# A change to a kernel

A Trainium2 kernel in Tile. Each change is traced through the code before it is run; then its result is given, and at the end why.

## The inputs

From the reference program:

~~~python
D_MODEL = 1024
BATCH = 1
SEQ = 512
DEPTH = 1
N_HEADS = 8
HEAD_DIM = 64
ATTN_WIDTH = N_HEADS * HEAD_DIM
MOBA_BLOCK = 256
MOBA_TOPK = 3
Q_BLOCK = 128
POOL_WINDOWS = (2, 4, 8, 16)
N_POOL_GROUPS = 4
POOL_WIDTH = D_MODEL // 2
POOL_GROUP = POOL_WIDTH // N_POOL_GROUPS
N_BUCKETS = 32
MAX_DISTANCE = 128
D_FF = 2816
CONV_WIDTH = 3
N_BRANCHES = 2
ALPHA = (2.0 * DEPTH) ** 0.25
BETA = (8.0 * DEPTH) ** -0.25
LN_EPS = 1e-5
IN_COLS = 3 * ATTN_WIDTH + POOL_WIDTH + N_BRANCHES * D_MODEL
NEG = -1e30
kernel_name = "hybrid_moba_pool_gated_deepnorm"
_drawn_inputs = setup_inputs
def setup_inputs(seed: int = 0) -> dict:
    key = jax.random.key(seed)
    ks = jax.random.split(key, 20)
    f32 = jnp.float32
    nrm = lambda k, shape, s: jax.random.normal(k, shape, f32) * s
    x = jax.random.normal(ks[0], (BATCH, SEQ, D_MODEL), f32)
    w_in = nrm(ks[1], (DEPTH, D_MODEL, IN_COLS), D_MODEL ** -0.5)
    col_scale = jnp.ones((IN_COLS,), f32).at[2 * ATTN_WIDTH:3 * ATTN_WIDTH].set(BETA)
    w_in = w_in * col_scale
    rel_bias = nrm(ks[2], (N_HEADS, N_BUCKETS), 0.5)
    w_pool_group = nrm(ks[3], (DEPTH, N_POOL_GROUPS, POOL_GROUP, POOL_GROUP), POOL_GROUP ** -0.5)
    pool_scale = 1.0 + nrm(ks[4], (DEPTH, POOL_WIDTH), 0.02)
    w_branch_attn = nrm(ks[5], (DEPTH, ATTN_WIDTH, D_MODEL), ATTN_WIDTH ** -0.5 * BETA)
    w_branch_pool = nrm(ks[6], (DEPTH, POOL_WIDTH, D_MODEL), POOL_WIDTH ** -0.5 * BETA)
    w_out = nrm(ks[7], (DEPTH, D_MODEL, D_MODEL), D_MODEL ** -0.5 * BETA)
    ln1_g = 1.0 + nrm(ks[8], (DEPTH, D_MODEL), 0.02)
    ln1_b = nrm(ks[9], (DEPTH, D_MODEL), 0.02)
    w_ffn_in = nrm(ks[10], (DEPTH, D_MODEL, 2 * D_FF), D_MODEL ** -0.5)
    conv_w = nrm(ks[11], (DEPTH, CONV_WIDTH, D_FF), CONV_WIDTH ** -0.5)
    conv_b = nrm(ks[12], (DEPTH, D_FF), 0.01)
    w_ffn_out = nrm(ks[13], (DEPTH, D_FF, D_MODEL), D_FF ** -0.5 * BETA)
    ln2_g = 1.0 + nrm(ks[14], (DEPTH, D_MODEL), 0.02)
    ln2_b = nrm(ks[15], (DEPTH, D_MODEL), 0.02)
    return {"x": x, "w_in": w_in, "rel_bias": rel_bias, "w_pool_group": w_pool_group,
            "pool_scale": pool_scale, "w_branch_attn": w_branch_attn, "w_branch_pool": w_branch_pool,
            "w_out": w_out, "ln1_g": ln1_g, "ln1_b": ln1_b, "w_ffn_in": w_ffn_in,
            "conv_w": conv_w, "conv_b": conv_b, "w_ffn_out": w_ffn_out,
            "ln2_g": ln2_g, "ln2_b": ln2_b}
def setup_inputs(seed=0):
    import zlib
    import numpy as np
    out = dict(_drawn_inputs(seed))
    spreads = {}
    factors = {'rel_bias': 8.0,
     'pool_scale': 25.232,
     'w_branch_attn': 3.195,
     'ln1_g': 2.857,
     'ln1_b': 2.706,
     'conv_b': 22.808,
     'ln2_g': 8.253,
     'ln2_b': 8.231}
    for name, (base, spread) in spreads.items():
        noise = np.random.default_rng([zlib.crc32(name.encode()), seed]).standard_normal(out[name].shape)
        drawn = base * np.exp(spread * noise) if base else spread * noise
        out[name] = __import__('jax').numpy.asarray(drawn.astype(out[name].dtype))
    for name, factor in factors.items():
        out[name] = (out[name] * factor).astype(out[name].dtype)
    return out
~~~

## The kernel

This version passes the check below. Lines that stand in the diff are not repeated here, as marked.

~~~python
import math
from contextlib import ExitStack
import concourse.bass as bass
import concourse.tile as tile
from concourse import mybir
from concourse._compat import with_exitstack
F32 = mybir.dt.float32
F32R = mybir.dt.float32r
AF = mybir.ActivationFunctionType
ALU = mybir.AluOpType
PSUM = bass.MemoryType.PSUM
P = 128
S = 512
D = 1024
KT = D // P
NT = S // P
H = 8
DH = 64
DFF = 2816
NF = DFF // P
POOL_WINDOWS = (2, 4, 8, 16)
N_BUCKETS = 32
MAX_DISTANCE = 128
ALPHA = 2.0 ** 0.25
EPS = 1e-5
NEG = -1e30
# ... lines 27 to 35 stand in the diff
    actp = ExitStack()
    act = actp.enter_context(tc.tile_pool(name="act", bufs=1, side="right"))
# ... lines 38 to 85 stand in the diff
        (wh, wl), (ah, al) = w, a
# ... lines 87 to 114 stand in the diff
    nc.gpsimd.memset(ident, 1.0)
# ... lines 116 to 221 stand in the diff
            nc.scalar.activation(pp[:, offs[i]:offs[i] + n], pp[:, offs[i]:offs[i] + n], AF.Exp,
                                 bias=nm[:, i:i + 1], accum_out=rs[:, i:i + 1])
        nc.vector.reciprocal(rs, rs)
        for i in range(NT):
# ... lines 226 to 299 stand in the diff
        nc.gpsimd.dma_start(xs[:, i, :], x[i * P:(i + 1) * P, :])
    def ln_rows(r):
# ... lines 302 to 317 stand in the diff
        nc.scalar.activation(r, mv[:, i, 1:2], AF.Sqrt, bias=eps_t)
        nc.vector.reciprocal(r, r)
        nc.vector.tensor_scalar(mv[:, i, 1:2], mv[:, i, 1:2], EPS, None, op0=ALU.add)
# ... lines 321 to 368 stand in the diff
        y = hw.tile([P, S], F32, tag="y", name=f"y{j}", bufs=3)
        nc.scalar.activation(y, a, AF.Identity, bias=cvp[:, j, 3:4], scale=cvp[:, j, 2:3])
        nc.vector.scalar_tensor_tensor(y[:, 1:], a[:, :S - 1], cvp[:, j, 1:2], y[:, 1:], op0=ALU.mult, op1=ALU.add)
        nc.vector.scalar_tensor_tensor(y[:, 2:], a[:, :S - 2], cvp[:, j, 0:1], y[:, 2:], op0=ALU.mult, op1=ALU.add)
        nc.scalar.activation(y, y, AF.Gelu)
        nc.vector.tensor_tensor(y, y, u, op=ALU.mult)
# ... lines 375 to 432 stand in the diff
                                 * (N_BUCKETS - max_exact) + 1e-9).astype(np.int64)
    return np.where(n < max_exact, n, np.minimum(large, N_BUCKETS - 1))
def kernel(x, w_in, rel_bias, w_pool_group, pool_scale, w_branch_attn, w_branch_pool, w_out, ln1_g, ln1_b,
           w_ffn_in, conv_w, conv_b, w_ffn_out, ln2_g, ln2_b):
    import numpy as np
    import concourse.bacc as bacc
    from concourse.bass_utils import run_bass_kernel_spmd
# ... lines 440 to 451 stand in the diff
    fi = np.asarray(w_ffn_in)[0]
    fi = np.stack([fi[:, :DFF].reshape(D, NF, P), fi[:, DFF:].reshape(D, NF, P)], axis=2).reshape(D, 2 * DFF)
    fo = np.asarray(w_ffn_out)[0]
# ... lines 455 to 470 stand in the diff
                   .reshape(4, NF, P).transpose(2, 1, 0)),
        "w_fo": c(fo.reshape(NF // 2, 2, P, 2, 512).transpose(3, 0, 2, 1, 4)).reshape(2, NF // 2, P, D),
    }
    nc = bacc.Bacc("TRN2", target_bir_lowering=False, num_devices=1)
# ... lines 475 to 481 stand in the diff
~~~

## The check

Each version is built for the chip and then run in the instruction-level simulator with its race detector on. The run must end, and the outputs must be finite and agree with the reference within bounds. A version can fail by a data race, a semaphore race, a deadlock, NaN or inf, wrong values, a read of memory that it has not written, or a refusal by the build. The simulator fills memory that was never written with NaN and refuses most reads of bytes that still belong to an earlier tile. Tile gives a tile its slot at its first write; tiles of one tag take their slots in the order in which the code first writes them, while other ready work may be reordered; a deadlock over slots is found when the kernel is built. The race detector takes semaphore waits and drains, with what follows from them, as order. Queue order serves between TensorE's matmuls and transposes, except in the row-tile case below; on another engine it does not order a compute instruction's write after an earlier compute instruction's read, whatever the distance. It also counts as data races, when nothing orders them, two engines on one PSUM bank and 32-partition quadrant, reads included; two matmuls from different row tiles of one tiling mode into one bank and quadrant; and two Pool instructions in which different Q7 cores both read or both write the same 16 partitions, the cores being counted from each operand's start partition. A wait on an engine's compute instruction covers its earlier compute instructions. Most reads of SBUF or PSUM bytes last written under another tensor's name are refused, padding included.

## Change 1, to the kernel above

~~~diff
--- before.py
+++ after.py
@@ -27,9 +27,16 @@
 STRIP = 640
 PAD = 16
 LEAD = 3
+RING = 5
+TMP = 4
+WARM = 6
+NKEEP = 12
+NLATE = 4
+NH = 2
+TAIL = 3
 @with_exitstack
-def layer_kernel(ctx: ExitStack, tc: tile.TileContext, xT, x, w_qkv, w_pg, relT, onehot, invcnt, w_group,
-                 pscale, w_br, w_out, ln1c, lnr, w_fi, convp, w_fo, out):
+def layer_kernel(ctx: ExitStack, tc: tile.TileContext, xT, x, w_v, w_c, rel_bias, invcnt, w_group,
+                 pscale, w_br, w_out, lnr, w_fi, convp, w_fo, out):
     nc = tc.nc
     const = ctx.enter_context(tc.tile_pool(name="const", bufs=1))
     wp = ctx.enter_context(tc.tile_pool(name="wp", bufs=1))
@@ -38,48 +45,51 @@
     ps = ctx.enter_context(tc.tile_pool(name="ps", bufs=8, space=PSUM))
     dram = ctx.enter_context(tc.tile_pool(name="dram", bufs=1, space=bass.MemoryType.DRAM))
     def bank(name):
-        return ps.tile([P, 512], F32, tag="ps", name=name)
+        return ps.tile([P, S], F32, tag="ps", name=name)
     def flip(v):
         (pst, pn), (_, n) = v.ap
         return bass.AP(tensor=v.tensor, offset=v.offset + P - 1, ap=[[pst, pn], [P, n // P], [-1, P]])
     def split(hi, lo, src):
         nc.scalar.activation(hi, src, AF.Copy)
         nc.vector.tensor_tensor(lo, src, hi.bitcast(F32), op=ALU.subtract)
-    chunks = []
-    for g in range(3):
-        for c in range(4):
-            chunks.append(w_qkv[g, c])
-    PG0 = len(chunks)
-    for j in range(20):
-        chunks.append(w_pg[j])
+    pairs = S // P
+    order = [("q", 0), ("k", 0), ("p", 0), ("p", 1)]
+    spare = [("p", 2), ("p", 3)] + [("g", 8 * g + f) for f in range(KT) for g in range(2)]
+    for p in range(1, pairs):
+        order += [("q", p), ("k", p), spare.pop(0), spare.pop(0)]
+    order += spare
+    first = {"q": 0, "k": 4, "p": 8, "g": 12}
+    chunks = [w_v[c] for c in range(4)]
+    C0 = len(chunks)
+    chunks += [w_c[first[n] + j] for n, j in order]
     BR0 = len(chunks)
-    for f in range(KT):
-        chunks.append(w_br[f])
+    chunks += [w_br[f] for f in range(KT)]
     WO0 = len(chunks)
-    for k in range(KT):
-        chunks.append(w_out[k * P:(k + 1) * P, :])
+    chunks += [w_out[k * P:(k + 1) * P, :] for k in range(KT)]
     FI0 = len(chunks)
-    for j in range(2 * NF):
-        chunks.append(w_fi[j])
+    chunks += [w_fi[j] for j in range(2 * NF)]
     FO0 = len(chunks)
-    for n in range(2):
-        for c in range(NF // 2):
-            chunks.append(w_fo[n, c])
+    chunks += [w_fo[n, c] for n in range(2) for c in range(NF // 2)]
     ready = {}
-    state = {"next": 0}
-    def fetch():
+    state = {"next": 0, "limit": WO0 - 1}
+    def fetch(pool=None):
         i = state["next"]
-        if i >= len(chunks):
-            return
         state["next"] = i + 1
         raw = wp.tile([P, D], F32, tag="wraw", name=f"wraw{i}", bufs=3)
-        nc.sync.dma_start(raw, chunks[i])
-        hi = wp.tile([P, D], F32R, tag="whi", name=f"whi{i}", bufs=5)
-        lo = wp.tile([P, D], F32R, tag="wlo", name=f"wlo{i}", bufs=5)
-        split(hi, lo, raw)
+        if pool is None:
+            hi = wp.tile([P, D], F32R, tag="whi", name=f"whi{i}", bufs=RING)
+            lo = wp.tile([P, D], F32R, tag="wlo", name=f"wlo{i}", bufs=RING)
+        else:
+            hi = pool.tile([P, D], F32R, name=f"whi{i}")
+            lo = pool.tile([P, D], F32R, name=f"wlo{i}")
+        parts = 2 if i == 0 else 1
+        for c in range(parts):
+            sl = slice(c * (D // parts), (c + 1) * (D // parts))
+            nc.sync.dma_start(raw[:, sl], chunks[i][:, sl])
+            split(hi[:, sl], lo[:, sl], raw[:, sl])
         ready[i] = (hi, lo)
     def weights(i):
-        while state["next"] <= min(i + LEAD, len(chunks) - 1):
+        while state["next"] <= min(i + LEAD, state["limit"]):
             fetch()
         return ready[i]
     def mm3(out_, w, a, start, stop):
@@ -87,28 +97,31 @@
         nc.tensor.matmul(out_, wh, ah, start=start, stop=False)
         nc.tensor.matmul(out_, wh, al, start=False, stop=False)
         nc.tensor.matmul(out_, wl, ah, start=False, stop=stop)
-    actT_hi = act.tile([P, KT, S], F32R, tag="actT_hi", name="xT_hi")
-    actT_lo = act.tile([P, KT, S], F32R, tag="actT_lo", name="xT_lo")
+    def split3(v, a):
+        return tuple(t.rearrange("p (a c) -> p a c", a=a) for t in v)
+    xT_hi = act.tile([P, KT, S], F32R, tag="actT_hi", name="xT_hi")
+    xT_lo = act.tile([P, KT, S], F32R, tag="actT_lo", name="xT_lo")
+    keepp = ExitStack()
+    keep = keepp.enter_context(tc.tile_pool(name="keep", bufs=1))
     attn = ExitStack()
-    ap = attn.enter_context(tc.tile_pool(name="ap", bufs=1))
     aw = attn.enter_context(tc.tile_pool(name="aw", bufs=2))
+    warm = const.tile([P, S], mybir.dt.bfloat16, name="warm")
+    nc.vector.memset(warm, 0.0)
+    wb_ = bank("warm_ps")
+    for i in range(WARM):
+        nc.tensor.matmul(wb_, warm[:, :P], warm, start=True, stop=True)
     for kt in range(KT):
-        xr = aw.tile([P, S], F32, tag="tmp", name=f"xr{kt}", bufs=6)
-        nc.scalar.dma_start(xr, xT[kt * P:(kt + 1) * P, :])
-        split(actT_hi[:, kt, :], actT_lo[:, kt, :], xr)
+        xr = aw.tile([P, S], F32, tag="tmp", name=f"xr{kt}", bufs=TMP)
+        (nc.scalar if kt < 2 else nc.sync).dma_start(xr, xT[kt * P:(kt + 1) * P, :])
+        split(xT_hi[:, kt, :], xT_lo[:, kt, :], xr)
         if kt % 2 == 0:
-            weights(kt // 2)
-    rel = ap.tile([33, H], F32, name="rel")
-    oh = aw.tile([33, STRIP], F32, tag="pp", name="oh")
-    nc.vector.memset(rel[32:33, :], 1.0)
-    nc.gpsimd.dma_start(rel[0:32, :], relT)
-    nc.gpsimd.dma_start(oh, onehot)
-    cinv = ap.tile([P, PAD], F32, name="cinv")
+            fetch()
+    rel = const.tile([H, N_BUCKETS], F32, name="rel")
+    nc.gpsimd.dma_start(rel, rel_bias)
+    cinv = const.tile([P, PAD], F32, name="cinv")
     nc.gpsimd.dma_start(cinv, bass.AP(tensor=invcnt.tensor, offset=invcnt.offset, ap=[[0, P], [1, PAD]]))
-    psc = ap.tile([P, 4], F32, name="psc")
+    psc = const.tile([P, 4], F32, name="psc")
     nc.gpsimd.dma_start(psc, pscale)
-    ln1t = const.tile([P, 2, KT], F32, name="ln1t")
-    nc.gpsimd.dma_start(ln1t, ln1c)
     cvp = const.tile([P, NF, 4], F32, name="cvp")
     nc.gpsimd.dma_start(cvp, convp)
     ident = const.tile([P, P], F32, name="ident")
@@ -116,106 +129,134 @@
     nc.gpsimd.affine_select(ident, ident, pattern=[[-1, P]], base=0, channel_multiplier=1,
                             compare_op=ALU.is_equal, fill=0.0)
     eps_t = const.tile([P, 1], F32, name="eps_t")
-    nc.vector.memset(eps_t, EPS)
-    wg_raw = aw.tile([P, 4, P], F32, tag="tmp", name="wg_raw", bufs=6)
+    nc.gpsimd.memset(eps_t, EPS)
+    wg_raw = aw.tile([P, 4, P], F32, tag="strip", name="wg_raw", bufs=3)
     nc.gpsimd.dma_start(wg_raw, w_group)
-    wg_hi = ap.tile([P, 4, P], F32R, name="wg_hi")
-    wg_lo = ap.tile([P, 4, P], F32R, name="wg_lo")
+    wg_hi = aw.tile([P, 4, P], F32R, name="wg_hi", bufs=1)
+    wg_lo = aw.tile([P, 4, P], F32R, name="wg_lo", bufs=1)
+    split(wg_hi, wg_lo, wg_raw)
     F_d = dram.tile([H, STRIP], F32, name="F_d")
-    F_sb = aw.tile([H, STRIP], F32, tag="pp", name="F_sb")
-    for n in range(2):
-        fb = bank(f"fb{n}")
-        nc.tensor.matmul(fb[:H, :STRIP // 2], rel, oh[:, n * (STRIP // 2):(n + 1) * (STRIP // 2)],
-                         start=True, stop=True)
-        nc.vector.tensor_copy(F_sb[:, n * (STRIP // 2):(n + 1) * (STRIP // 2)], fb[:H, :STRIP // 2])
+    F_sb = aw.tile([H, STRIP], F32, tag="pp", name="F_sb", bufs=3)
+    nc.gpsimd.memset(F_sb[:, S:], NEG)
+    lo_ = 0
+    for b, n in _bucket_runs():
+        e = F_sb[:, S - lo_ - n:S - lo_]
+        (pst, pn), _ = rel.ap
+        nc.gpsimd.tensor_copy(e, bass.AP(tensor=rel.tensor, offset=rel.offset + b, ap=[[pst, pn], [0, n]]))
+        lo_ += n
     nc.gpsimd.dma_start(F_d, F_sb)
     strips = {}
     def load_strip(h):
-        strips[h] = aw.tile([P, S], F32, tag="strip", name=f"strip{h}", bufs=2)
-        nc.sync.dma_start(strips[h], bass.AP(tensor=F_d.tensor, offset=F_d.offset + h * STRIP,
-                                             ap=[[1, P], [1, S]]))
+        strips[h] = aw.tile([P, S], F32, tag="strip", name=f"strip{h}", bufs=3)
+        nc.gpsimd.dma_start(strips[h], bass.AP(tensor=F_d.tensor, offset=F_d.offset + h * STRIP,
+                                               ap=[[1, P], [1, S]]))
     load_strip(0)
     load_strip(1)
-    qT = aw.tile([P, 4, S], F32, tag="qkv", name="qT", bufs=3)
-    kTt = aw.tile([P, 4, S], F32, tag="qkv", name="kTt", bufs=3)
-    vv = aw.tile([P, NT, H * DH], F32, tag="qkv", name="vv", bufs=3)
-    for g in range(3):
-        bs = [bank(f"b{g}_{j}") for j in range(4)]
-        for kt in range(KT):
-            wh, wl = weights(4 * g + kt // 2)
-            wh = wh.rearrange("p (a c) -> p a c", a=2)[:, kt % 2, :]
-            wl = wl.rearrange("p (a c) -> p a c", a=2)[:, kt % 2, :]
-            for j in range(4):
-                if g < 2:
-                    mm3(bs[j], (wh[:, j * P:(j + 1) * P], wl[:, j * P:(j + 1) * P]),
-                        (actT_hi[:, kt, :], actT_lo[:, kt, :]), kt == 0, kt == KT - 1)
-                else:
-                    mm3(bs[j], (actT_hi[:, kt, j * P:(j + 1) * P], actT_lo[:, kt, j * P:(j + 1) * P]),
-                        (wh, wl), kt == 0, kt == KT - 1)
-        for j in range(4):
-            if g == 0:
-                nc.scalar.activation(flip(qT[:, j, :]), bs[j], AF.Copy, scale=DH ** -0.5)
-            elif g == 1:
-                nc.vector.tensor_copy(kTt[:, j, :], bs[j])
-            else:
+    vv = aw.tile([P, NT, H * DH], F32, name="vv", bufs=1)
+    bs = [bank(f"v{j}") for j in range(NT)]
+    for kt in range(KT):
+        wh, wl = split3(weights(kt // 2), 2)
+        wh, wl = wh[:, kt % 2, :], wl[:, kt % 2, :]
+        xs_ = [(xT_hi[:, kt, j * P:(j + 1) * P], xT_lo[:, kt, j * P:(j + 1) * P]) for j in range(NT)]
+        last = kt == KT - 1
+        if last:
+            for j in range(NT):
+                mm3(bs[j], xs_[j], (wh, wl), False, True)
                 nc.scalar.activation(vv[:, j, :], bs[j], AF.Copy)
-    split(wg_hi, wg_lo, wg_raw)
-    gates = ap.tile([P, 16, S], F32, name="gates")
-    zT = ap.tile([P, 4, S], F32, name="zT")
-    oT_hi = ap.tile([P, 4, S], F32R, name="oT_hi")
-    oT_lo = ap.tile([P, 4, S], F32R, name="oT_lo")
+        else:
+            for n, (a, b) in enumerate(((0, 0), (1, 0), (0, 1))):
+                for j in range(NT):
+                    nc.tensor.matmul(bs[j], xs_[j][a], (wh, wl)[b], start=kt == 0 and n == 0, stop=False)
+    gates = keep.tile([P, NKEEP, S], F32, name="gates")
+    zT = keep.tile([P, 4, S], F32, name="zT")
+    oT = keep.tile([P, 4, S], F32, name="oT")
+    gslot = {}
     dif = {}
-    def pg_tile(j):
-        wh, wl = weights(PG0 + j)
-        wh = wh.rearrange("p (a c) -> p a c", a=KT)
-        wl = wl.rearrange("p (a c) -> p a c", a=KT)
-        b = bank(f"pg{j}")
-        for kt in range(KT):
-            mm3(b, (wh[:, kt, :], wl[:, kt, :]), (actT_hi[:, kt, :], actT_lo[:, kt, :]), kt == 0, kt == KT - 1)
-        if j >= 4:
-            nc.vector.tensor_copy(gates[:, j - 4, :], b)
-            return
+    Q1 = {}
+    K1 = {}
+    KL = {}
+    def q_done(p, b):
+        for e in range(2):
+            own, oth = slice(e * DH, (e + 1) * DH), slice((1 - e) * DH, (2 - e) * DH)
+            t = aw.tile([P, S], F32R, tag="q1", name=f"q1_{2 * p + e}", bufs=4)
+            nc.scalar.activation(flip(t[own, :]), b[own, :], AF.Copy, scale=DH ** -0.5)
+            nc.vector.scalar_tensor_tensor(flip(t[oth, :]), b[own, :], DH ** -0.5, flip(t[own, :]).bitcast(F32),
+                                           op0=ALU.mult, op1=ALU.subtract)
+            Q1[2 * p + e] = t
+    def k_done(p, b):
+        kl = aw.tile([P, S], F32R, tag="kl", name=f"kl_{p}", bufs=2)
+        for e in range(2):
+            own, oth = slice(e * DH, (e + 1) * DH), slice((1 - e) * DH, (2 - e) * DH)
+            t = aw.tile([P, S], F32R, tag="k1", name=f"k1_{2 * p + e}", bufs=4)
+            nc.scalar.activation(t[own, :], b[own, :], AF.Copy)
+            nc.scalar.activation(t[oth, :], b[own, :], AF.Copy)
+            nc.vector.tensor_tensor(kl[own, :], b[own, :], t[own, :].bitcast(F32), op=ALU.subtract)
+            K1[2 * p + e] = t
+        KL[p] = kl
+    def pool_in(j, b):
         w = POOL_WINDOWS[j]
-        pt = aw.tile([P, PAD + S], F32, tag="tmp", name=f"pt{j}", bufs=6)
+        pt = aw.tile([P, PAD + S], F32, tag="tmp", name=f"pt{j}", bufs=TMP)
         nc.gpsimd.memset(pt[:, :PAD], 0.0)
         nc.scalar.activation(pt[:, PAD:], b, AF.Copy)
         cur, sh = pt, 1
         while sh < w:
-            nxt = aw.tile([P, PAD + S], F32, tag="tmp", name=f"pw{j}_{sh}", bufs=6)
-            lo_ = 2 * sh - 1
-            nc.gpsimd.tensor_tensor(nxt[:, lo_:], cur[:, lo_:], cur[:, lo_ - sh:PAD + S - sh], op=ALU.add)
+            nxt = aw.tile([P, PAD + S], F32, tag="tmp", name=f"pw{j}_{sh}", bufs=TMP)
+            o = 2 * sh - 1
+            nc.gpsimd.tensor_tensor(nxt[:, o:], cur[:, o:], cur[:, o - sh:PAD + S - sh], op=ALU.add)
             cur, sh = nxt, 2 * sh
-        d = aw.tile([P, S], F32, tag="tmp", name=f"dif{j}", bufs=6)
+        d = aw.tile([P, S], F32, tag="tmp", name=f"dif{j}", bufs=TMP)
         nc.vector.scalar_tensor_tensor(d, cur[:, PAD:], 1.0 / w, pt[:, PAD:], op0=ALU.mult, op1=ALU.subtract)
         nc.vector.tensor_tensor(d[:, :w - 1], cur[:, PAD:PAD + w - 1], cinv[:, :w - 1], op=ALU.mult)
         nc.vector.tensor_tensor(d[:, :w - 1], d[:, :w - 1], pt[:, PAD:PAD + w - 1], op=ALU.subtract)
-        dh = aw.tile([P, S], F32R, tag="difh", name=f"difh{j}", bufs=1)
-        dl = aw.tile([P, S], F32R, tag="difl", name=f"difl{j}", bufs=1)
+        dh = aw.tile([P, S], F32R, tag="difh", name=f"difh{j}", bufs=2)
+        dl = aw.tile([P, S], F32R, tag="difl", name=f"difl{j}", bufs=2)
         split(dh, dl, d)
         dif[j] = (dh, dl)
     def pool_out(j):
         b = bank(f"zb{j}")
         mm3(b, (wg_hi[:, j, :], wg_lo[:, j, :]), dif[j], True, True)
         nc.scalar.activation(zT[:, j, :], b, AF.Copy, scale=psc[:, j:j + 1])
+    def in_tile(n):
+        kind, j = order[n]
+        wh, wl = split3(weights(C0 + n), KT)
+        b = bank(f"{kind}{j}")
+        for kt in range(KT):
+            mm3(b, (wh[:, kt, :], wl[:, kt, :]), (xT_hi[:, kt, :], xT_lo[:, kt, :]), kt == 0, kt == KT - 1)
+        if kind == "q":
+            q_done(j, b)
+        elif kind == "k":
+            k_done(j, b)
+        elif kind == "p":
+            pool_in(j, b)
+        elif len(gslot) < NKEEP:
+            gslot[j] = gates[:, len(gslot), :]
+            nc.vector.tensor_copy(gslot[j], b)
+        else:
+            gslot[j] = late[:, len(gslot) - NKEEP, :]
+            nc.scalar.activation(gslot[j], b, AF.Sigmoid)
+    Ps = {}
     PTs = {}
-    Ps = {}
-    ob = {}
+    offs = [0, P, 3 * P, 6 * P]
     def scores(h):
         if h + 2 < H:
             load_strip(h + 2)
-        hp, r0 = h // 2, DH * (h % 2)
+        p, e = h // 2, h % 2
+        own = slice(e * DH, (e + 1) * DH)
         nm = aw.tile([P, NT], F32, tag="nm", name=f"nm{h}")
         rs = aw.tile([P, NT], F32, tag="rs", name=f"rs{h}")
-        pp = aw.tile([P, 10 * P], F32, tag="pp", name=f"pp{h}", bufs=2)
-        offs = [0, P, 3 * P, 6 * P]
+        pp = aw.tile([P, 10 * P], F32, tag="pp", name=f"pp{h}", bufs=3)
+        b01 = bank(f"sc{h}_01")
+        dst = [b01[:, :2 * P], b01[:, 2 * P:], bank(f"sc{h}_2")[:, :3 * P], bank(f"sc{h}_3")]
+        for i in range(NT):
+            n = max(2, i + 1) * P
+            q = slice(i * P, (i + 1) * P)
+            nc.tensor.matmul(dst[i], Q1[h][:, q], K1[h][:, :n], start=True, stop=False)
+            nc.tensor.matmul(dst[i], Q1[h][own, q], KL[p][own, :n], start=False, stop=True)
         for i in range(NT):
             n = (i + 1) * P
-            b = bank(f"sc{h}_{i}")
-            nc.tensor.matmul(b[:, :n], qT[r0:r0 + DH, hp, i * P:(i + 1) * P], kTt[r0:r0 + DH, hp, :n],
-                             start=True, stop=True)
-            nc.vector.tensor_tensor_reduce(out=pp[:, offs[i]:offs[i] + n], in0=b[:, :n], in1=strips[h][:, S - n:],
-                                           scale=1.0, scalar=-3.0e38, op0=ALU.add, op1=ALU.max,
-                                           accum_out=nm[:, i:i + 1])
+            nc.vector.tensor_tensor_reduce(out=pp[:, offs[i]:offs[i] + n], in0=dst[i][:, :n],
+                                           in1=strips[h][:, S - n:], scale=1.0, scalar=-3.0e38,
+                                           op0=ALU.add, op1=ALU.max, accum_out=nm[:, i:i + 1])
         nc.vector.tensor_scalar(nm, nm, -1.0, None, op0=ALU.mult)
         for i in range(NT):
             n = (i + 1) * P
@@ -226,74 +267,92 @@
             n = (i + 1) * P
             nc.gpsimd.tensor_scalar(pp[:, offs[i]:offs[i] + n], pp[:, offs[i]:offs[i] + n], rs[:, i:i + 1], 1.0,
                                     op0=ALU.mult, op1=ALU.mult)
-        Ps[h] = (pp, offs)
+        Ps[h] = pp
+    toff = {0: 0, 1: S, 3: S + 3 * P, 2: 2 * S}
     def trans(h):
-        pp, offs = Ps[h]
-        PT = aw.tile([P, NT, S], F32, tag="PT", name=f"PT{h}", bufs=1)
+        pp = Ps[h]
+        PT = aw.tile([P, 10 * P], F32, tag="PT", name=f"PT{h}", bufs=2)
+        bk = [bank(f"tr{h}_{n}") for n in range(3)]
+        for kb in (0, 1, 3, 2):
+            o = toff[kb]
+            for i in range(kb, NT):
+                c = o + (i - kb) * P
+                nc.tensor.transpose(bk[c // S][:, c % S:c % S + P], pp[:, offs[i] + kb * P:offs[i] + (kb + 1) * P],
+                                    ident)
+        nc.scalar.activation(PT[:, :S], flip(bk[0]), AF.Copy)
+        nc.vector.tensor_copy(PT[:, S:2 * S], flip(bk[1]))
+        nc.vector.tensor_copy(PT[:, 2 * S:], flip(bk[2][:, :2 * P]))
+        PTs[h] = PT
+    def pv(p):
+        b = bank(f"ob{p}")
         for kb in range(NT):
-            b = bank(f"tr{h}_{kb}")
-            for i in range(kb, NT):
-                nc.tensor.transpose(b[:, i * P:(i + 1) * P], pp[:, offs[i] + kb * P:offs[i] + (kb + 1) * P], ident)
-            if kb % 2 == 0:
-                nc.vector.tensor_copy(PT[:, kb, kb * P:], flip(b[:, kb * P:]))
-            else:
-                nc.scalar.activation(PT[:, kb, kb * P:], flip(b[:, kb * P:]), AF.Copy)
-        PTs[h] = PT
-    def pv(h):
-        hp, r0 = h // 2, DH * (h % 2)
-        if h % 2 == 0:
-            ob[hp] = bank(f"ob{hp}")
-        b = ob[hp]
-        for kb in range(NT):
-            nc.tensor.matmul(b[r0:r0 + DH, kb * P:], vv[:, kb, h * DH:(h + 1) * DH], PTs[h][:, kb, kb * P:],
-                             start=kb == 0, stop=kb == NT - 1)
-        if h % 2 == 1:
-            split(oT_hi[:, hp, :], oT_lo[:, hp, :], b)
-    order = list(range(20))
-    def bg(n):
+            n = (NT - kb) * P
+            for e in range(2):
+                h = 2 * p + e
+                nc.tensor.matmul(b[e * DH:(e + 1) * DH, kb * P:], vv[:, kb, h * DH:(h + 1) * DH],
+                                 PTs[h][:, toff[kb]:toff[kb] + n], start=kb == 0, stop=kb == NT - 1)
+        nc.scalar.activation(oT[:, p, :], b, AF.Copy)
+    todo = list(range(len(order)))
+    due = []
+    def bg(n=1):
         for _ in range(n):
-            if order:
-                pg_tile(order.pop(0))
-    scores(0)
-    bg(2)
-    for h in range(1, H):
-        scores(h)
-        bg(1)
-        trans(h - 1)
-        bg(1)
-        pv(h - 1)
-        if 1 <= h <= 4:
-            pool_out(h - 1)
-    bg(2)
-    trans(H - 1)
-    bg(1)
-    pv(H - 1)
-    bg(20)
-    zT_hi = aw.tile([P, 4, S], F32R, tag="qkv", name="zT_hi", bufs=3)
-    zT_lo = aw.tile([P, 4, S], F32R, tag="qkv", name="zT_lo", bufs=3)
+            if len(todo) > NLATE:
+                t = todo.pop(0)
+                in_tile(t)
+                if due and due[0][0] <= t - 2:
+                    pool_out(due.pop(0)[1])
+                if order[t][0] == "p":
+                    due.append((t, order[t][1]))
+    bg(3)
+    for p in range(pairs):
+        scores(2 * p)
+        bg()
+        scores(2 * p + 1)
+        bg()
+        trans(2 * p)
+        bg()
+        trans(2 * p + 1)
+        bg()
+        pv(p)
+    bg(len(todo))
+    attn.close()
+    bra = ExitStack()
+    bp = bra.enter_context(tc.tile_pool(name="bp", bufs=1, reuse_waits="tile"))
+    late = bp.tile([P, NLATE, S], F32, name="late")
+    zT_hi = bp.tile([P, 4, S], F32R, name="zT_hi")
+    zT_lo = bp.tile([P, 4, S], F32R, name="zT_lo")
+    oT_hi = bp.tile([P, 4, S], F32R, name="oT_hi")
+    oT_lo = bp.tile([P, 4, S], F32R, name="oT_lo")
     for k in range(4):
         split(zT_hi[:, k, :], zT_lo[:, k, :], zT[:, k, :])
+    for k in range(4):
+        split(oT_hi[:, k, :], oT_lo[:, k, :], oT[:, k, :])
+    while todo:
+        in_tile(todo.pop(0))
     mx_hi = act.tile([P, KT, S], F32R, tag="actT_hi", name="mx_hi")
     mx_lo = act.tile([P, KT, S], F32R, tag="actT_lo", name="mx_lo")
+    ext = actp.enter_context(tc.tile_pool(name="ext", bufs=1, side="right"))
     for f in range(KT):
-        wh, wl = weights(BR0 + f)
-        wh = wh.rearrange("p (a c) -> p a c", a=KT)
-        wl = wl.rearrange("p (a c) -> p a c", a=KT)
+        if f == KT - LEAD:
+            state["limit"] = WO0 + RING - 1
+        wh, wl = split3(weights(BR0 + f), KT)
         for g in range(2):
-            nc.scalar.activation(gates[:, 8 * g + f, :], gates[:, 8 * g + f, :], AF.Sigmoid)
+            if gslot[8 * g + f].tensor is gates.tensor:
+                nc.scalar.activation(gslot[8 * g + f], gslot[8 * g + f], AF.Sigmoid)
         m = []
         for br in (1, 0):
             b = bank(f"br{f}_{br}")
             for k in range(4):
                 src = (zT_hi[:, k, :], zT_lo[:, k, :]) if br else (oT_hi[:, k, :], oT_lo[:, k, :])
                 mm3(b, (wh[:, 4 * br + k, :], wl[:, 4 * br + k, :]), src, k == 0, k == 3)
-            t = aw.tile([P, S], F32, tag="tmp", name=f"m{f}_{br}", bufs=6)
-            nc.vector.tensor_tensor(t, gates[:, 8 * br + f, :], b, op=ALU.mult)
+            t = bp.tile([P, S], F32, tag="m", name=f"m{f}_{br}", bufs=4)
+            nc.vector.tensor_tensor(t, gslot[8 * br + f], b, op=ALU.mult)
             m.append(t)
-        mt = aw.tile([P, S], F32, tag="tmp", name=f"mt{f}", bufs=6)
+        mt = bp.tile([P, S], F32, tag="mt", name=f"mt{f}", bufs=2)
         nc.gpsimd.tensor_tensor(mt, m[1], m[0], op=ALU.add)
         split(mx_hi[:, f, :], mx_lo[:, f, :], mt)
-    attn.close()
+    bra.close()
+    keepp.close()
     hw = ctx.enter_context(tc.tile_pool(name="hw", bufs=1, reuse_waits="tile"))
     xs = hw.tile([P, NT, D], F32, name="xs")
     for i in range(NT):
@@ -302,16 +361,17 @@
         t = hw.tile([P, 2, D], F32, tag="lnb", name=f"lnb{r}")
         nc.gpsimd.dma_start(t, bass.AP(tensor=lnr.tensor, offset=lnr.offset + r * D, ap=[[0, P], [D, 2], [1, D]]))
         return t
-    lnb1 = ln_rows(0)
+    lnb = ln_rows(0)
     hT_hi = hw.tile([P, KT, S], F32R, name="hT_hi")
     hT_lo = hw.tile([P, KT, S], F32R, name="hT_lo")
-    st = const.tile([P, NT, 2, 6], F32, name="st")
+    st = const.tile([P, NT, 4, 6], F32, name="st")
     mv = const.tile([P, NT, 2], F32, name="mv")
     rstd = const.tile([P, NT, 2], F32, name="rstd")
-    def add_residual(i, n, b):
-        sl = xs[:, i, n * 512:(n + 1) * 512]
+    def add_residual(i, c0, c1, b):
+        sl = xs[:, i, c0:c1]
         nc.vector.scalar_tensor_tensor(sl, sl, ALPHA, b, op0=ALU.mult, op1=ALU.add)
-        nc.vector.bn_stats(st[:, i, n, :], sl)
+        for q in range(c0 // 256, c1 // 256):
+            nc.vector.bn_stats(st[:, i, q, :], xs[:, i, q * 256:(q + 1) * 256])
     def stats(i):
         nc.vector.bn_aggr(mv[:, i, :], st[:, i].rearrange("p a b -> p (a b)"))
         r, t = rstd[:, i, 0:1], rstd[:, i, 1:2]
@@ -321,48 +381,55 @@
         nc.vector.scalar_tensor_tensor(t, r, mv[:, i, 1:2], r, op0=ALU.mult, op1=ALU.mult)
         nc.vector.tensor_scalar(t, t, -0.5, 1.5, op0=ALU.mult, op1=ALU.add)
         nc.vector.tensor_tensor(r, r, t, op=ALU.mult)
-    KO = 5
-    wb = {}
-    for i in range(NT):
+    def normalise(i, c0, c1, eng=None):
+        eng = eng or nc.vector
+        sl = xs[:, i, c0:c1]
+        eng.scalar_tensor_tensor(sl, sl, mv[:, i, 0:1], lnb[:, 0, c0:c1], op0=ALU.subtract, op1=ALU.mult)
+        eng.scalar_tensor_tensor(sl, sl, rstd[:, i, 0:1], lnb[:, 1, c0:c1], op0=ALU.mult, op1=ALU.add)
+    def ln1_vec(i, wb):
         for n in range(2):
-            wb[i, n] = bank(f"wo{i}_{n}")
-    def wo_mm(i, n, k):
-        wh, wl = weights(WO0 + k)
-        c = slice(n * 512, (n + 1) * 512)
-        t = slice(i * P, (i + 1) * P)
-        mm3(wb[i, n], (mx_hi[:, k, t], mx_lo[:, k, t]), (wh[:, c], wl[:, c]), k == 0, k == KT - 1)
-    for k in range(KO):
-        for i in range(NT):
-            for n in range(2):
-                wo_mm(i, n, k)
-    for i in range(NT):
+            add_residual(i, n * 512, (n + 1) * 512, wb[n])
+        stats(i)
         for n in range(2):
-            for k in range(KO, KT):
-                wo_mm(i, n, k)
-    def ln1_vec(i):
-        for n in range(2):
-            add_residual(i, n, wb[i, n])
-        stats(i)
-        nc.vector.tensor_scalar(xs[:, i, :], xs[:, i, :], mv[:, i, 0:1], rstd[:, i, 0:1],
-                                op0=ALU.subtract, op1=ALU.mult)
+            normalise(i, n * 512, (n + 1) * 512)
     def ln1_T(i):
         for n in range(2):
             b = bank(f"ht{i}_{n}")
             for k in range(4):
                 kt = 4 * n + k
                 nc.tensor.transpose(b[:, k * P:(k + 1) * P], xs[:, i, kt * P:(kt + 1) * P], ident)
-            hn = hw.tile([P, 4, P], F32, tag="y", name=f"hn{i}_{n}", bufs=3)
-            for k in range(4):
-                kt = 4 * n + k
-                nc.scalar.activation(hn[:, k, :], b[:, k * P:(k + 1) * P], AF.Identity,
-                                     bias=ln1t[:, 1, kt:kt + 1], scale=ln1t[:, 0, kt:kt + 1])
-            split(hT_hi[:, 4 * n:4 * n + 4, i * P:(i + 1) * P], hT_lo[:, 4 * n:4 * n + 4, i * P:(i + 1) * P], hn)
-        nc.gpsimd.tensor_tensor(xs[:, i, :], xs[:, i, :], lnb1[:, 0, :], op=ALU.mult)
-        nc.gpsimd.tensor_tensor(xs[:, i, :], xs[:, i, :], lnb1[:, 1, :], op=ALU.add)
+            split(hT_hi[:, 4 * n:4 * n + 4, i * P:(i + 1) * P], hT_lo[:, 4 * n:4 * n + 4, i * P:(i + 1) * P],
+                  b.rearrange("p (a c) -> p a c", a=4))
+    def wo_mm(wb, i, k):
+        wh, wl = ready[WO0 + k]
+        t = slice(i * P, (i + 1) * P)
+        for n in range(2):
+            c = slice(n * 512, (n + 1) * 512)
+            mm3(wb[n], (mx_hi[:, k, t], mx_lo[:, k, t]), (wh[:, c], wl[:, c]), k == 0, k == KT - 1)
+    wb = {i: [bank(f"wo{i}_{n}") for n in range(2)] for i in range(2)}
+    for k in range(KT):
+        while state["next"] < min(WO0 + KT, WO0 + k + 1 + LEAD):
+            fetch(ext if state["next"] >= WO0 + RING else None)
+        for i in range(2):
+            wo_mm(wb[i], i, k)
+    ln1_vec(0, wb[0])
+    ln1_vec(1, wb[1])
+    wb[2] = [bank(f"wo2_{n}") for n in range(2)]
+    for k in range(KT):
+        wo_mm(wb[2], 2, k)
+    ln1_T(0)
+    ln1_T(1)
+    ln1_vec(2, wb[2])
+    wb[3] = [bank(f"wo3_{n}") for n in range(2)]
+    for k in range(KT):
+        wo_mm(wb[3], 3, k)
+        if k < RING:
+            state["limit"] = FI0 + k
+            fetch()
+    ln1_T(2)
+    ln1_vec(3, wb[3])
     def fi_mm(j, b, t):
-        wh, wl = weights(FI0 + j)
-        wh = wh.rearrange("p (a c) -> p a c", a=KT)
-        wl = wl.rearrange("p (a c) -> p a c", a=KT)
+        wh, wl = split3(weights(FI0 + j), KT)
         for kt in range(KT):
             mm3(b[:, t], (wh[:, kt, :], wl[:, kt, :]), (hT_hi[:, kt, t], hT_lo[:, kt, t]), kt == 0, kt == KT - 1)
     def gated(j, a, u):
@@ -375,58 +442,67 @@
         nc.scalar.activation(fT_hi[:, j, :], y, AF.Copy)
         nc.gpsimd.tensor_tensor(fT_lo[:, j, :], y, fT_hi[:, j, :].bitcast(F32), op=ALU.subtract)
     actp.close()
-    fw = ctx.enter_context(tc.tile_pool(name="fw", bufs=1, side="right"))
+    fw = ctx.enter_context(tc.tile_pool(name="fw", bufs=1, side="right", reuse_waits="tile"))
     fT_hi = fw.tile([P, NF, S], F32R, name="fT_hi")
     fT_lo = fw.tile([P, NF, S], F32R, name="fT_lo")
-    halves = [slice(0, 256), slice(256, 512)]
-    for i in range(NT):
-        ln1_vec(i)
-        if i < 3:
-            ln1_T(i)
-    NH = 2
     hb = {}
     for j in range(2 * NH):
         hb[j] = bank(f"fi{j}")
-        fi_mm(j, hb[j], halves[0])
+        fi_mm(j, hb[j], slice(0, 256))
     ln1_T(3)
     for j in range(2 * NH):
-        fi_mm(j, hb[j], halves[1])
+        state["limit"] = FI0 + RING + j
+        fi_mm(j, hb[j], slice(256, 512))
         if j % 2:
             gated(j // 2, hb[j - 1], hb[j])
+    state["limit"] = len(chunks) - 1
     for j in range(NH, NF):
         a, u = bank(f"a{j}"), bank(f"u{j}")
         fi_mm(2 * j, a, slice(0, S))
         fi_mm(2 * j + 1, u, slice(0, S))
         gated(j, a, u)
-    lnb2 = ln_rows(2)
-    TAIL = 3
+    lnb = ln_rows(2)
+    dummy = const.tile([P, 1], F32, name="dummy")
+    nc.scalar.activation(dummy, eps_t, AF.Sqrt)
     for n in range(2):
         bs = [bank(f"fo{n}_{i}") for i in range(NT)]
-        def fo_mm(i, k):
-            wh, wl = weights(FO0 + n * (NF // 2) + k // 2)
-            wh = wh.rearrange("p (a c) -> p a c", a=2)[:, k % 2, :]
-            wl = wl.rearrange("p (a c) -> p a c", a=2)[:, k % 2, :]
+        def fo_mm(i, k, c=slice(0, 512), end=True):
+            wh, wl = split3(weights(FO0 + n * (NF // 2) + k // 2), 2)
             t = slice(i * P, (i + 1) * P)
-            mm3(bs[i], (fT_hi[:, k, t], fT_lo[:, k, t]), (wh, wl), k == 0, k == NF - 1)
+            mm3(bs[i][:, c], (fT_hi[:, k, t], fT_lo[:, k, t]), (wh[:, k % 2, c], wl[:, k % 2, c]),
+                k == 0, end and k == NF - 1)
         kc = NF - 2 * TAIL
         for k in range(kc):
             for i in range(NT):
                 fo_mm(i, k)
         for i in range(NT):
-            for k in range(kc, NF):
-                fo_mm(i, k)
-            add_residual(i, n, bs[i])
+            if n == 1 and i == NT - 1:
+                for c in range(2):
+                    cs = slice(c * 256, (c + 1) * 256)
+                    for k in range(kc, NF):
+                        fo_mm(i, k, cs, c == 1)
+                    add_residual(i, 512 + c * 256, 768 + c * 256, bs[i][:, cs])
+            else:
+                for k in range(kc, NF):
+                    fo_mm(i, k)
+                add_residual(i, n * 512, (n + 1) * 512, bs[i])
             if n == 1:
                 stats(i)
                 for c in range(2):
-                    sl = xs[:, i, c * 512:(c + 1) * 512]
-                    nc.vector.scalar_tensor_tensor(sl, sl, mv[:, i, 0:1], lnb2[:, 0, c * 512:(c + 1) * 512],
-                                                   op0=ALU.subtract, op1=ALU.mult)
-                    nc.vector.scalar_tensor_tensor(sl, sl, rstd[:, i, 0:1], lnb2[:, 1, c * 512:(c + 1) * 512],
-                                                   op0=ALU.mult, op1=ALU.add)
-                    nc.sync.dma_start(out[i * P:(i + 1) * P, c * 512:(c + 1) * 512], sl)
-def _bucket(n):
+                    normalise(i, c * 512, (c + 1) * 512)
+                    nc.sync.dma_start(out[i * P:(i + 1) * P, c * 512:(c + 1) * 512], xs[:, i, c * 512:(c + 1) * 512])
+def _bucket_runs():
+    b = _bucket_of_dist()
+    runs = []
+    for v in b:
+        if runs and runs[-1][0] == v:
+            runs[-1][1] += 1
+        else:
+            runs.append([int(v), 1])
+    return runs
+def _bucket_of_dist():
     import numpy as np
+    n = np.arange(S)
     max_exact = N_BUCKETS // 2
     nf = np.maximum(n, 1).astype(np.float64)
     large = max_exact + np.floor(np.log(nf / max_exact) / math.log(MAX_DISTANCE / max_exact)
@@ -440,12 +516,6 @@
     c = np.ascontiguousarray
     x2 = np.asarray(x)[0]
     wi = np.asarray(w_in)[0]
-    m = np.arange(STRIP)
-    dist = S - 1 - m
-    onehot = np.zeros((N_BUCKETS + 1, STRIP), np.float32)
-    ok = dist >= 0
-    onehot[_bucket(dist[ok]), m[ok]] = 1.0
-    onehot[N_BUCKETS, ~ok] = NEG
     def cols(w):
         k, n = w.shape
         return c(w.reshape(k // P, P, n // P, P).transpose(2, 1, 0, 3)).reshape(n // P, P, k)
@@ -455,16 +525,14 @@
     arrays = {
         "xT": c(x2.T),
         "x": c(x2),
-        "w_qkv": c(wi[:, :1536].reshape(4, 2, P, 3, 512).transpose(3, 0, 2, 1, 4)).reshape(3, 4, P, D),
-        "w_pg": cols(wi[:, 1536:]),
-        "relT": c(np.asarray(rel_bias).T),
-        "onehot": onehot,
+        "w_v": c(wi[:, 1024:1536].reshape(4, 2, P, 512).transpose(0, 2, 1, 3)).reshape(4, P, D),
+        "w_c": cols(np.concatenate([wi[:, :1024], wi[:, 1536:]], axis=1)),
+        "rel_bias": np.asarray(rel_bias),
         "invcnt": (1.0 / np.arange(1, PAD + 1, dtype=np.float32)).reshape(1, PAD),
         "w_group": c(np.asarray(w_pool_group)[0].transpose(1, 0, 2)),
         "pscale": c(np.asarray(pool_scale)[0].reshape(4, P).T),
         "w_br": cols(np.concatenate([np.asarray(w_branch_attn)[0], np.asarray(w_branch_pool)[0]], axis=0)),
         "w_out": c(np.asarray(w_out)[0]),
-        "ln1c": c(np.stack([np.asarray(ln1_g)[0].reshape(KT, P).T, np.asarray(ln1_b)[0].reshape(KT, P).T], axis=1)),
         "lnr": c(np.stack([np.asarray(a)[0] for a in (ln1_g, ln1_b, ln2_g, ln2_b)])),
         "w_fi": cols(fi),
         "convp": c(np.concatenate([np.asarray(conv_w)[0], np.asarray(conv_b)], axis=0)
@@ -475,7 +543,7 @@
     args = {n: nc.dram_tensor(f"in_{n}", a.shape, mybir.dt.from_np(a.dtype), kind="ExternalInput").ap()
             for n, a in arrays.items()}
     out = nc.dram_tensor("out_0", (S, D), F32, kind="ExternalOutput").ap()
-    with tile.TileContext(nc) as tc:
+    with tile.TileContext(nc, linearize=True) as tc:
         layer_kernel(tc, out=out, **args)
     r = run_bass_kernel_spmd(nc, [{f"in_{n}": a for n, a in arrays.items()}], core_ids=[0])
     return r.results[0]["out_0"].reshape(1, S, D)
~~~

### Trace

1. The hunks in order.
   - Constants and signature: RING=5, TMP=4, WARM=6, NKEEP=12, NLATE=4, NH=2, TAIL=3, LEAD still 3.
   - Weight chunks are reordered (`w_v`, `w_c`), `fetch` takes a pool, and `weights` fetches only up to `state["limit"]`. Tags are `wraw` (3), `whi` and `wlo` (5).
   - Warm-up matmuls, x load, consts, and `F_sb` built from `_bucket_runs`. Strips have 3 bufs.
   - The v phase is separate. `q_done` and `k_done` make F32R `q1`, `k1` and `kl`. `in_tile` uses `gates` or `late`.
   - `scores` puts two blocks in one bank. `trans` packs ten blocks into three banks, and `pv` takes a head pair.
   - Pools `keep`, `bp` and `ext` are new. The w_out phase is rewritten with `ext` and limits; LN1 applies gain and bias before the transposes.
   - Feed-forward: limits on the first chunks, and the last output tile in column halves.
   - Host arrays change, and `TileContext(nc, linearize=True)` is set.

2. Does `order` match `w_c`? `spare` has 2+16 = 18 entries. Four entries, then three rounds of four, then 12 spare give 28. Host columns 4096-512 = 3584 are 28 tiles: q at 0, k at 4, p at 8, g at 12. These agree.

3. Are bias bytes right and written? `F_sb[:, S:]` gets NEG and the runs cover distances 0 to 511 at m = 511-d. A strip reads m = p+c up to 638, inside 640. For block i, row p and column c, distance is n-1-p-c, matching query n-1-p after the flip. `rel` is loaded by DMA before the Pool copies, all at partitions 0 to 7. It closes in the code.

4. Is the three-term product kept? `q1` holds hi in `own` and lo in `oth`; `k1` holds hi in both. The K=128 product gives hi·hi + lo·hi, and the K=64 product with `kl` gives hi·lo. `scalar_tensor_tensor` has one PSUM and one SBUF input, so the one-PSUM-input rule holds.

5. Does `dst[1]`'s start in `b01` damage `dst[0]`? The Trainium skill's PSUM page says `first_mm` clears bits over the bank, not data. Group 0 has issued its last matmul by then, so its columns 0 to 255 survive. The row tile within one head is always that head's `own`, so two row tiles of one mode do not meet there.

6. Transposes: offsets 0, 512, 896 and 1024 for kb 0, 1, 3, 2 fill banks 0, 1, 1, 2. `bk[2]` is written over 256 columns and read over 256. `pv` reads up to 1024+256 = 1280, the size of `PT`.

7. Ring tags in the attention loop.
   - Tile t=0 makes Q1 heads 0 and 1; t=4 makes 2 and 3; t=8 makes 4 and 5 after `scores(3)`.
   - `difh`: t=2 and t=3 fill both; `pool_out` runs at t=4 and t=5; t=6 and t=7 refill.
   - `tmp` with four: for w=16, `pt`, pw1, pw2, pw4 are live; pw8 takes pw1, last read for pw2; `d` takes pw2. Slots come from a free pool, so the long-lived `pt` is not in the way.
   - `pp`: `F_sb`, pp0, pp1, then pp2 after `F_d` is written. All close.

8. Gates: keep-tiles run t = 10, 11, 14 to 23, which is 12, then four late ones. `late` exists before they run, and xT is last read there, before `mx_hi` takes its tag.

9. Weight ring through w_out.
   - At f=5, limit is WO0+4, and by f=7 next is WO0+3.
   - Loop k=0 fetches WO0+3, k=1 fetches WO0+4, and k=2, 3, 4 fetch +5, +6, +7 into `ext`.
   - The third-tile loop frees WO0+k before `fetch()` of FI0+k. The five-slot count holds in program order.
   - The `ext` names differ per chunk; if the default tag follows the given name, they are separate slots.

10. Weight ring through the first feed-forward tiles. During the first halves, limit FI0+4 stops all prefetch: chunks 0 to 4 fill five slots. In the second halves, j=2 fetches chunk 5 after chunk 0's last read, and j=3 fetches 6 after chunk 1's. This closes in program order. The old kernel had no such limits here.

11. Weight ring through the output projection, where `state["limit"] = len(chunks) - 1`. Each chunk holds two k-blocks, and kc = 22-6 = 16. For n=0 the main loop ends at k=15, chunk 7, with chunks up to FO0+10 fetched.
   - Tail i=0, k=16: `weights(FO0+8)` fetches FO0+11, taking a slot of a finished chunk.
   - k=18: `weights(FO0+9)` fetches FO0+12. Live are 8, 9, 10, 11, 12: five slots, all full.
   - k=20: `weights(FO0+10)` fetches FO0+13, a sixth tile. Chunks 8, 9 and 10 are still read by `fo_mm(1, 16)` onward, through i=3, all later in the text.

12. Does anything free a slot before whi13's first write? Chunk 8's last reader is `fo_mm(3, 17)`. Without linearisation the scheduler could leave the split of chunk 13 waiting and issue the matmuls of i=1 to 3, which are ready. That reordering carried the old kernel through the same tail. With `linearize=True`, read as issue in written order, the split stands before those matmuls: it needs the release of whi8, and that release needs instructions behind it. The builder then has a slot that nothing earlier can free. If linearising only fixed each engine's own queue, TensorE would run ahead and the cycle would vanish; the printed code does not show which.

13. Remaining places. In the last tile, columns 0 to 255 are read by VectorE between matmul groups on the same bank; Tile orders same-bank pairs within a tensor, and start bits were set by the k=0 matmul. `bn_stats` covers 256-column quarters, four per row, matching `st`. `normalise` computes (x-mean)·g, then ·rstd + b, which is right. PSUM use peaks under eight banks in w_out: four, then two more.

14. Weighing: the values and banks trace through. The one place where the written order asks for more than it has is the n=0 tail: six live weight tiles in five slots of `whi` and `wlo`, with the frees written later. The forecast is a slot deadlock found at build, with doubt over how strict the linear order is.

Verdict before the run: it deadlocks (chance of passing: 38 in 100).

### Result

The version deadlocked.

~~~text
DeadlockException: Deadlock detected!
Tile whi105_4437 (needed by I-4440, InstActivation from kernel.py::53) is waiting for a slot of tag 'whi' of pool 'wp' (bufs=5); all of that tag's slots are held by whi100_4323, whi101_4353, whi102_4383, whi103_4413, whi104_4425.
If the tiles on a line above must be live at the same time, raise bufs= for their tag or give some of them another tag.
  line 546, in kernel: with tile.TileContext(nc, linearize=True) as tc:
~~~

## Trying a fix

Steps 11 and 12 found this: FO0 is 92, so whi105 is FO0+13, fetched at i=0, k=20, while whi100 to whi104 fill RING=5 and whi100's readers come later. A repair can hold that fetch until the last row tile, as the feed-forward limits do.

~~~diff
--- before.py
+++ after.py
@@ -477,4 +477,6 @@
                 fo_mm(i, k)
         for i in range(NT):
+            top = len(chunks) - 1
+            state["limit"] = top if i == NT - 1 else min(top, FO0 + n * (NF // 2) + kc // 2 + RING - 1)
             if n == 1 and i == NT - 1:
                 for c in range(2):
~~~

For n=0 and i below 3 the limit is 92+8+4 = 104, so five tiles fill five slots. At i=3, k=20 chunk 105 is fetched after fo_mm(3, 17), the last reader of 100; chunk 106 follows 101. For n=1 the limit stays at 113, the last chunk. No tile is added. The remaining risk is a later fault hidden by the deadlock, such as the read of a half bank between matmuls in the last tile. Chance of passing: 85 in 100.

The patched version stopped with an error in the simulator.

~~~text
RuntimeError: Attempt to read from psum tensor fo1_3_4517 but that data is in the middle of an accumulation group. 
~~~

### A second try, on top of the first

The first try's cause was right and its patch held: no deadlock shows, and the simulator now runs until another fault, hidden by the first, appears. It refuses a read of fo1_3, tile i=3 of n=1, inside an accumulation group. In the last tile, fo_mm(i, k, cs, c == 1) passes False at c=0, so end and k == NF - 1 is false for columns 0 to 255. add_residual reads those columns before the c=1 matmuls give the bank its stop. Step 13 passed over that flag. A repair can close a group before each read. Setting end=True alone would leave c=1 adding, without a start, to a group already stopped. A bank per half gives each its own start and stop, and keeps the early read.

~~~diff
--- before.py
+++ after.py
@@ -467,13 +467,19 @@
     for n in range(2):
         bs = [bank(f"fo{n}_{i}") for i in range(NT)]
-        def fo_mm(i, k, c=slice(0, 512), end=True):
+        half = bank("fo1_half") if n == 1 else None
+        def fo_mm(i, k, c=slice(0, 512)):
             wh, wl = split3(weights(FO0 + n * (NF // 2) + k // 2), 2)
             t = slice(i * P, (i + 1) * P)
-            mm3(bs[i][:, c], (fT_hi[:, k, t], fT_lo[:, k, t]), (wh[:, k % 2, c], wl[:, k % 2, c]),
-                k == 0, end and k == NF - 1)
+            o = half if c.start else bs[i]
+            mm3(o[:, c], (fT_hi[:, k, t], fT_lo[:, k, t]), (wh[:, k % 2, c], wl[:, k % 2, c]),
+                k == 0, k == NF - 1)
         kc = NF - 2 * TAIL
         for k in range(kc):
             for i in range(NT):
-                fo_mm(i, k)
+                if n == 1 and i == NT - 1:
+                    fo_mm(i, k, slice(0, 256))
+                    fo_mm(i, k, slice(256, 512))
+                else:
+                    fo_mm(i, k)
         for i in range(NT):
             top = len(chunks) - 1
@@ -483,6 +489,6 @@
                     cs = slice(c * 256, (c + 1) * 256)
                     for k in range(kc, NF):
-                        fo_mm(i, k, cs, c == 1)
-                    add_residual(i, 512 + c * 256, 768 + c * 256, bs[i][:, cs])
+                        fo_mm(i, k, cs)
+                    add_residual(i, 512 + c * 256, 768 + c * 256, (half if c else bs[i])[:, cs])
             else:
                 for k in range(kc, NF):
~~~

Each half now starts at k=0 and stops at k=21 in a bank of its own, before add_residual reads it. TensorE fills fo1_half while VectorE reads fo1_3, so the two engines use different banks. Five banks are live for n=1 out of eight, and the n=0 banks are all read earlier in the text. The weight order is unchanged, so the limit of the first try still holds. What remains is a value error or race that the stopped run did not reach. Chance of passing: 86 in 100.

The patched version passed the check.

The run confirms that both faults are gone with `linearize=True` kept; it was in the simulator, not on a chip. The patch cures the deadlock and gives up only some prefetch distance in the n=0 tail. The half-bank edits cure the second fault for the check, at the cost of one PSUM bank and of two half-width sets of matmuls in place of one for k below 16 in the last tile. The second try's statement about setting `end=True` alone was not run. On hardware the c=1 matmuls would still add to what earlier matmuls left in their columns, since a stop clears no bits. A `LEAD` of 2 would also keep that tail within five slots, but was not run.

## Why change 1 failed

The rule that decides comes from the first message and the added `linearize=True`: the waiting `split` may not be passed by matmuls written later, though these would release its slot. The kernel before the change had the same tail, lead and five slots, protected by the scheduler's freedom to issue the ready matmuls first.

The second rule comes from the simulator: for matmuls called as in this kernel, a PSUM read is refused while its accumulation group lacks its `stop`. This is a rule of the check. The Trainium skill's PSUM page says that hardware allows a synchronised read of a partial sum and that `last_mm` has no observable effect. The last matmul into columns 0 to 255 is written before the read, and Tile orders the two, so the refused read would have found finished sums. The half-bank edits make the check accept the read and change no value. The kernel before the change read each output bank only after its last matmul.

On a chip. The build stops while the instructions are being ordered, so no program exists and nothing reaches a chip.

The trace in hindsight. The forecast was right, with the right cause; steps 11 and 12 decided it. One label is false: step 9 says "The third-tile loop frees WO0+k", but the loop with `fetch()` is the `wb[3]` one, the fourth tile; the count stands. Step 13 says that VectorE reads "between matmul groups", but the c=0 read falls inside the group, whose `stop` comes only with c=1; the simulator refused it. Step 14's "the values and banks trace through" is false for the check for the same reason. Step 12 left open how strict `linearize=True` is; the message settles that later matmuls do not pass the waiting split. Step 9 left the `ext` tags open; the patched version keeps those lines and passes.

To carry over. When `linearize=True` is added to a kernel with a prefetch ring, count the live tiles at each fetch in written order. A fetch that needs a slot whose last reader is written later deadlocks, even if free scheduling built it. When an output is cut into parts that are read early, the simulator also asks, for matmuls called as in this kernel, that each part's group has its `stop` before the read.
